# A change to a kernel

A Trainium2 kernel in Tile. Each change is traced through the code before it is run; then its result is given, and at the end why.

## The inputs

From the reference program:

~~~python
D_MODEL = 1024
BATCH = 1
SEQ = 512
DEPTH = 2
PLE_DIM = 256
HEAD_DIM = 64
DA_HEADS = 4
DA_V = 2 * HEAD_DIM
DA_QK = DA_HEADS * 2 * HEAD_DIM
DA_WIDTH = DA_HEADS * DA_V
MLA_HEADS = 8
MLA_NOPE = 64
MLA_ROPE = 32
MLA_V = 64
MLA_Q_RANK = 256
MLA_KV_RANK = 128
MLA_WIDTH = MLA_HEADS * MLA_V
SW_HEADS = 8
SW_KV_HEADS = 2
SW_GROUP = SW_HEADS // SW_KV_HEADS
SW_WINDOW = 128
SW_WIDTH = SW_HEADS * HEAD_DIM
N_BRANCHES = 3
REL_BUCKETS = 32
REL_MAX_DIST = 128
BIAS_HEADS = DA_HEADS + SW_HEADS
Q_BLOCK = 128
ROPE_THETA = 10000.0
EPS = 1e-6
NEG = -1e30
IN_SIZES = (DA_QK, DA_QK, DA_WIDTH, DA_WIDTH,
            MLA_Q_RANK, MLA_KV_RANK, MLA_ROPE, MLA_WIDTH,
            SW_HEADS * HEAD_DIM, SW_KV_HEADS * HEAD_DIM, SW_KV_HEADS * HEAD_DIM, SW_WIDTH,
            N_BRANCHES * D_MODEL)
IN_TOTAL = sum(IN_SIZES)
N_A_LAYERS = DEPTH // 2
N_B_LAYERS = DEPTH - N_A_LAYERS
RMS_EPS = 1e-6
RET_HEADS = D_MODEL // 256
RET_QK_DIM = D_MODEL // RET_HEADS
RET_CHUNK = 128
def setup_inputs(seed=0):
    out = dict(first_inputs(seed))
    for name, value in second_inputs(seed + 1).items():
        if name != "x":
            out[name + "_2"] = value
    return out
def setup_inputs(seed=0):
    import zlib
    import numpy as np
    out = dict(_drawn_inputs(seed))
    spreads = {}
    factors = {'mla_q_norm': 3.226,
     'sw_sinks': 3.552,
     'ret_gn_gain_2': 4.827,
     'kv_norm_2': 5.278,
     'norm_mix_post_2': 4.051,
     'norm_ffn_pre_2': 3.164,
     'norm_ffn_post_2': 4.727,
     'ffn_conv_b_2': 4.657}
    for name, (base, spread) in spreads.items():
        noise = np.random.default_rng([zlib.crc32(name.encode()), seed]).standard_normal(out[name].shape)
        drawn = base * np.exp(spread * noise) if base else spread * noise
        out[name] = __import__('jax').numpy.asarray(drawn.astype(out[name].dtype))
    for name, factor in factors.items():
        out[name] = (out[name] * factor).astype(out[name].dtype)
    return out
~~~

## The kernel

This version passes the check below. Parts that the changes do not touch are left out, as marked.

~~~python
import math
import heapq
import itertools
from contextlib import ExitStack
import numpy as np
import concourse.bass as bass
import concourse.tile as tile
from concourse import mybir
F32 = mybir.dt.float32
F32R = mybir.dt.float32r
I32 = mybir.dt.int32
AF = mybir.ActivationFunctionType
ALU = mybir.AluOpType
AX = mybir.AxisListType
S = 512
D = 1024
BIG = 1e30
EPS = 1e-6
DFF = 2816
SWAP16 = [(i + 16) % 32 for i in range(32)]
LAT = dict(
    ba=4000, ca=1300, fa=9000, pa=4000, bb=3800, cb=1500, fb=3000, pb=3000, bc=3000, cc=1300, fc=3000, pc=2500,
# ... lines 23 to 25 left out
PAIRS = np.concatenate([np.arange(64 * h, 64 * h + 64) for j in range(4) for h in (j, j + 4)])
# ... lines 27 to 53 left out
        for nm in ("w_br_a", "w_br_b", "w_br_c", "w_out", "w_ple_gate", "w_ple_proj"):
# ... lines 55 to 77 left out
ROWS = {
# ... lines 79 to 82 left out
KU = 4
def weight_plan():
    plan, off = {}, 0
    for key, parts in weight_slabs():
        nkt = ROWS[parts[0][0][0]] // 128
        cols = sum(len(c) for _, c in parts)
        units = []
        for k0 in range(0, nkt, KU):
            nk = min(KU, nkt - k0)
            units.append((off, k0, nk, cols))
            off += 128 * nk * cols
        plan[key] = units
    return plan, off
# ... lines 96 to 100 left out
        for (nm, l), cols in parts:
# ... lines 102 to 111 left out
def t5_bucket(n):
    n = np.maximum(n, 0)
    nf = np.maximum(n, 1).astype(np.float32)
    large = 16 + (np.log(nf / np.float32(16)) / np.float32(math.log(8.0)) * np.float32(16)).astype(np.int32)
    return np.where(n < 16, n, np.minimum(large, 31))
# ... lines 117 to 152 left out
SMALL = [
# ... lines 154 to 158 left out
    for nm in SMALL:
# ... lines 160 to 170 left out
    for nm, a in constants().items():
        arrays["c_" + nm] = np.ascontiguousarray(a)
    return arrays
class Units:
    def __init__(self, net, key, pool=None):
        self.net, self.key, self.pool = net, key, pool
        self.plan = net.plan[key]
        self.nkt = self.plan[-1][1] + self.plan[-1][2]
        self.cols = self.plan[0][3]
        self.scale = net.gain_cols(key, self.cols)
        self.t = {}
    def __getitem__(self, k):
        if k not in self.t:
# ... lines 184 to 188 left out
            raw = net.raw_p.tile([128, 1024], F32, tag="raw", name="raw")[:, 0:n * cols]
# ... lines 190 to 192 left out
            for i in range(n):
                hi = (self.pool or net.w_p).tile([128, 512], F32R, tag="whi", name="whi", bufs=8)[:, 0:cols]
                lo = (self.pool or net.w_p).tile([128, 512], F32R, tag="wlo", name="wlo", bufs=8)[:, 0:cols]
# ... lines 196 to 208 left out
class Net:
    def __init__(self, nc, tc, A, ctx):
        self.nc, self.tc, self.A, self.ctx = nc, tc, A, ctx
        self.plan, _ = weight_plan()
        pool = lambda name, bufs, **kw: ctx.enter_context(tc.tile_pool(name=name, bufs=bufs, **kw))
        self.per = pool("per", 1)
        self.raw_p = pool("raw", 2)
        self.w_p = pool("w", 8)
        self.ps = pool("ps", 1, space=bass.MemoryType.PSUM)
        self.dram = pool("dram", 1, space=bass.MemoryType.DRAM)
        self.sm = pool("sm", 3)
        self.hT = self.per.tile([128, 8, S], F32R, name="hThi")
        self.lT = self.per.tile([128, 8, S], F32R, name="hTlo")
        self.ident = self.per.tile([128, 128], F32, name="ident")
        nc.sync.dma_start(out=self.ident, in_=A["c_ident"])
        self.mhalf = self.per.tile([128, 4], F32, name="mhalf")
        nc.gpsimd.memset(self.mhalf, -0.5)
        self.gains = self.per.tile([128, 11, 8], F32, name="gains")
# ... lines 227 to 231 left out
    def gain_cols(self, key, cols):
        if key.startswith("dkq"):
            return [(0, 256, 6), (256, 512, 3)]
        for pre, g in (("dv", 6), ("up0", 4), ("up1", 5), ("rqk", 2), ("rv", 2), ("rg", 2)):
            if key.startswith(pre):
                return [(0, cols, g)]
        if key[:2] in ("qb", "kv"):
            return [(0, cols, (7 if key[0] == "q" else 9) + int(key[-1]))]
        if key[:-1] in ("av", "az", "aq", "ak", "b", "bz", "cq", "ckv", "cz") or key[0] == "g":
            return [(0, cols, int(key[1]) if key[0] == "g" else int(key[-1]))]
    def adv(self, ns):
        self.clock += ns
    def later(self, ns, fn, ev=None):
        self.seq += 1
        heapq.heappush(self.heap, (self.clock + ns, self.seq, fn, ev))
    def pop(self):
        due, _, fn, ev = heapq.heappop(self.heap)
        self.clock = max(self.clock, due)
        fn()
        if ev is not None:
            self.events.add(ev)
    def tick(self):
        while self.heap and self.heap[0][0] <= self.clock:
            self.pop()
    def need(self, *evs):
        for ev in evs:
            while ev not in self.events:
                self.pop()
    def drain(self):
        while self.heap:
            self.pop()
    def run(self, *gens):
        for g in gens:
            for _ in g:
                self.tick()
# ... lines 267 to 270 left out
        def done():
            fly[0] -= 1
# ... lines 273 to 284 left out
    def pool(self, name, bufs=1):
        return self.tc.tile_pool(name=name, bufs=bufs, reuse_waits="tile")
    def mm(self):
        return self.ps.tile([128, 512], F32, tag="mm", name="mm", bufs=4)
    def sc(self):
        return self.ps.tile([128, 512], F32, tag="sc", name="sc", bufs=3)
    def ob(self):
        return self.ps.tile([128, 512], F32, tag="ob", name="ob", bufs=1)
    def first(self):
        return self.per.tile([128, 4, 512], F32, tag="first", name="first", bufs=1)
    def small(self, n, tag, bufs=None):
        return self.sm.tile([128, n], F32, tag=tag, name=tag, bufs=bufs)
    def mm3(self, out, a, b, start, stop):
        mm = self.nc.tensor.matmul
        mm(out, a[0], b[0], start=start, stop=False)
        mm(out, a[0], b[1], start=False, stop=False)
        mm(out, a[1], b[0], start=False, stop=stop)
        self.adv(3 * (max(107.0, out.shape[1] / 2.4) + 2.5))
    def mm4(self, out, a, b, start=True, stop=True):
        self.nc.tensor.matmul(out, a, b, start=start, stop=stop)
        self.adv(max(216.0, 4 * out.shape[1] / 2.4))
    def tr(self, out, in_):
        self.nc.tensor.transpose(out, in_, self.ident)
        self.adv(110)
    def proj_n(self, key, x, evac, c0=0, c1=None, units=None, mode="pair", ready=None):
        u = units or Units(self, key)
        c1 = u.cols if c1 is None else c1
        groups = ((0, 1), (2, 3)) if mode == "pair" else ((0,), (1,), (2,), (3,))
        for grp in groups:
            if ready:
                self.need(*[ready + (b,) for b in grp])
            pss = [self.mm()[:, 0:c1 - c0] for _ in grp]
            for k in range(u.nkt):
                hi, lo = u[k]
                for b, ps in zip(grp, pss):
                    self.mm3(ps, x(k, b), (hi[:, c0:c1], lo[:, c0:c1]), k == 0, k == u.nkt - 1)
                    if k == u.nkt - 1:
                        evac(b, ps)
                yield
    def proj_n_long(self, key, x, evac, tail=6, ready=None, other=False):
# ... lines 325 to 333 left out
        for b in range(4):
# ... lines 335 to 337 left out
            evac(b, pss[b])
    def proj_t(self, key, x, evac, m0=0, m1=None, units=None, ready=None, halves=1):
        u = units or Units(self, key)
        m1 = u.cols if m1 is None else m1
        ms = list(range(m0, m1, 128))
        if halves == 2:
            groups = [(ms, 0, 256), (ms, 256, 512)]
        else:
            groups = [(ms[i:i + 2], 0, S) for i in range(0, len(ms), 2)]
        pss = {}
        for grp, ta, tb in groups:
            if ready:
                self.need(*[ready + (b,) for b in range(ta // 128, tb // 128)])
            for m in grp:
                if m not in pss:
                    pss[m] = self.mm()
            for k in range(u.nkt):
                hi, lo = u[k]
                for m in grp:
                    mc = min(128, m1 - m)
                    self.mm3(pss[m][0:mc, ta:tb], (hi[:, m:m + mc], lo[:, m:m + mc]), x(k, ta, tb),
                             k == 0, k == u.nkt - 1)
                    if k == u.nkt - 1 and tb == S:
                        evac((m - m0) // 128, pss[m][0:mc, :])
                yield
    @staticmethod
    def xn(pair):
        h, l = pair
        return lambda k, b: (h[:, k, 128 * b:128 * b + 128], l[:, k, 128 * b:128 * b + 128])
    @staticmethod
    def xt(pair):
        h, l = pair
        return lambda k, a, b: (h[:, k, a:b], l[:, k, a:b])
    def rstd(self, ssq, n, count, more=None):
        nc = self.nc
        a, y = self.small(n, f"rs_a{n}"), self.small(n, f"rs_y{n}")
        if more is None:
            nc.gpsimd.tensor_scalar(a, ssq, 1.0 / count, EPS, op0=ALU.mult, op1=ALU.add)
        else:
            nc.gpsimd.tensor_scalar(a, ssq, more, 1.0 / count, op0=ALU.add, op1=ALU.mult)
        nc.gpsimd.tensor_tensor(out=y, in0=a, in1=self.mhalf[:, 0:n], op=ALU.pow)
        return y
# ... lines 380 to 392 left out
    def to_hT(self, src, b, scale=None):
        for j in range(2):
            self.split_t(src[:, 512 * j:512 * j + 512], self.hT[:, 4 * j:4 * j + 4, 128 * b:128 * b + 128],
                         self.lT[:, 4 * j:4 * j + 4, 128 * b:128 * b + 128], scale=scale)
    def sumsq(self, src, junk, tag, bufs=None):
        s = self.small(1, tag, bufs)
        self.nc.scalar.activation(junk, src, AF.Square, accum_out=s)
        return s
    def norm_h(self, pool, x, hbufs=2):
        h = pool.tile([128, D], F32, tag="h", name="h", bufs=hbufs)
        r = self.rstd(self.sumsq(x, h, "ssq"), 1, D)
        self.nc.scalar.activation(h, x, AF.Copy, scale=r)
        return h
    def new_x(self, name):
        return [self.dram.tile([128, D], F32, name=f"{name}_{b}") for b in range(4)]
    def sq(self, ps, tag, bufs=None):
        junk = self.per.tile([128, 512], mybir.dt.bfloat16, tag="junk", name="junk", bufs=1)
        return self.sumsq(ps, junk, tag, bufs)
    def tail0(self, gain):
        m0 = self.first()
        gpost = self.per.tile([128, D], F32, tag="gpost", name="gpost", bufs=1)
        self.nc.sync.dma_start(out=gpost, in_=gain.partition_broadcast(128))
        ss = {}
        def ev(b, ps):
            ss[b] = self.sq(ps, "ss0", bufs=8)
            self.nc.vector.tensor_tensor(out=m0[:, b, :], in0=ps, in1=gpost[:, 0:512], op=ALU.mult)
            self.nc.gpsimd.tensor_scalar(ss[b], ss[b], D * EPS, None, op0=ALU.add)
        return (m0, ss, gpost), ev
    def tail1(self, P, half, gen, xs, xo, nxt, keep=None):
        nc = self.nc
        m0, ss, gpost = half
        def ev(b, ps):
            s1 = self.sq(ps, "ss1")
            xb = P.tile([128, D], F32, tag="xb", name="xb", bufs=2) if keep is None else keep[b]
            nc.gpsimd.dma_start(out=xb, in_=xs[b])
            r = self.rstd(s1, 1, D, ss[b])
            t = P.tile([128, 512], F32, tag="t", name="t", bufs=2)
            nc.vector.tensor_tensor(out=t, in0=ps, in1=gpost[:, 512:], op=ALU.mult)
            for src, c0 in ((m0[:, b, :], 0), (t, 512)):
                xv = xb[:, c0:c0 + 512]
                nc.vector.scalar_tensor_tensor(out=xv, in0=src, scalar=r, in1=xv, op0=ALU.mult, op1=ALU.add)
                if xo is not None:
                    nc.gpsimd.dma_start(out=xo[b][:, c0:c0 + 512], in_=xv)
            nxt(b, xb)
        self.run(gen(ev))
    def norm_next(self, P, ev, delay, hbufs=2):
        def f(b, x):
            h = self.norm_h(P, x, hbufs)
            self.later(delay, lambda: self.to_hT(h, b), ev=(ev, b))
        return f
    def first_n(self, key, ev, pool=None, units=None):
        t = self.first()
        self.run(self.proj_n(key, self.xn((self.hT, self.lT)), lambda b, ps: self.nc.scalar.copy(t[:, b, :], ps),
                             units=units or Units(self, key, pool), mode="tok", ready=(ev,)))
        return t
    def softmax_rows(self, ps, t, bias, nm, den, init=3 * BIG):
        nc = self.nc
        nc.vector.tensor_tensor_reduce(out=t, in0=ps, in1=bias, scale=1.0, scalar=init,
                                       op0=ALU.add, op1=ALU.min, accum_out=nm)
        nc.scalar.activation(t, t, AF.Exp, bias=nm, scale=-1.0, accum_out=den)
    def w4(self, P):
        return P.tile([128, 512], F32, tag="w4", name="w4", bufs=4)
    def st(self, P, bufs=4):
        return P.tile([128, 512], F32, tag="s", name="s", bufs=bufs)
    def copy(self, out, in_):
        self.flip ^= 1
        if self.flip:
            self.nc.scalar.copy(out, in_)
        else:
            self.nc.vector.tensor_copy(out, in_)
    def transposed(self, P, blocks):
        tp = self.sc()
        for j, t in enumerate(blocks):
            self.tr(tp[:, 128 * j:128 * j + 128], t)
        pt = self.w4(P)
        self.copy(pt[:, 0:128 * len(blocks)], tp[:, 0:128 * len(blocks)])
        return pt
    def pv_pair(self, o, n, pt, v):
        for kb in range(n):
            for s in range(2):
                self.nc.tensor.matmul(o[64 * s:64 * s + 64, :], v(s, kb), pt(s, kb), start=kb == 0, stop=kb == n - 1)
            self.adv(269)
    def finish_t(self, P, o, r, z, gh, gl, ev, delay):
        nc = self.nc
        m = r.shape[1]
        n = 128 * m
        wb, u = self.w4(P)[:, 0:n], self.w4(P)[:, 0:n]
        nc.scalar.activation(wb.rearrange("p (m s e) -> p m s e", m=m, s=2),
                             r.unsqueeze(3).to_broadcast([128, m, 2, 64]), AF.Copy)
        uv = u.rearrange("p (m t) -> p m t", m=m)
        nc.vector.tensor_tensor(out=uv, in0=o, in1=z, op=ALU.mult)
        def f():
            rb = self.sc()[:, 0:n]
            for j in range(m):
                self.tr(rb[:, 128 * j:128 * j + 128], wb[:, 128 * j:128 * j + 128])
            nc.vector.tensor_tensor(out=u, in0=rb, in1=u, op=ALU.mult)
            nc.scalar.activation(gh, uv, AF.Copy)
            nc.gpsimd.tensor_tensor(out=gl, in0=uv, in1=gh.bitcast(F32), op=ALU.subtract)
        self.later(delay, f, ev=ev)
    def biases(self, p):
        nc, A = self.nc, self.A
        tab = p.tile([32, 12], F32, name="tab")
        nc.sync.dma_start(out=tab, in_=A["rel_bias"])
        self.nb = []
        for nm, h0, n, w, c0 in (("da", 0, 4, 512, 0), ("sw", 4, 8, 128, 128)):
            oh = p.tile([32, w], F32, name=f"oh{nm}")
            nc.sync.dma_start(out=oh, in_=A[f"c_oh_{nm}"])
            len_ = 640 if nm == "da" else 384
            v = p.tile([128, n, len_], F32, name=f"v{nm}")
            nc.gpsimd.memset(v, BIG)
            per = 512 // w
            for j in range(0, n, per):
                ps = self.mm()
                for i in range(per):
                    self.mm4(ps[:, w * i:w * i + w], tab[:, h0 + j + i:h0 + j + i + 1].to_broadcast([32, 128]), oh)
                nc.vector.tensor_scalar(v[:, j:j + per, c0:c0 + w], ps.rearrange("p (h c) -> p h c", h=per), -1.0, None,
                                        op0=ALU.mult)
            row = len_ + 1
            d = self.dram.tile([n, 128 * row], F32, name=f"nb{nm}")
            ap = d[:, :]
            nc.gpsimd.dma_start(out=bass.AP(ap.tensor, ap.offset, [[row, 128], [128 * row, n], [1, len_]]), in_=v)
            self.nb.append(bass.AP(ap.tensor, ap.offset + 127, [[len_, 128], [128 * row, n], [1, len_ - 128]]))
    def setup_rope(self, pool):
        nc, A = self.nc, self.A
        cs = pool.tile([128, S], F32, name="ropec")
        sn = pool.tile([128, S], F32, name="ropes")
        with self.pool("rsetup") as p:
            pi = p.tile([128, S], I32, name="pi")
            nc.sync.dma_start(out=pi, in_=A["positions"].rearrange("o s -> (o s)").partition_broadcast(128))
            iv = p.tile([128, 1], F32, name="iv")
            sg = p.tile([128, 1], F32, name="sg")
            nc.sync.dma_start(out=iv, in_=A["c_invf"])
            nc.sync.dma_start(out=sg, in_=A["c_sgn"])
            ang = p.tile([128, S], F32, name="ang")
            nc.vector.tensor_copy(ang, pi)
            nc.vector.tensor_scalar(ang, ang, iv, None, op0=ALU.mult)
            k = p.tile([128, S], F32, name="k")
            r = p.tile([128, S], F32, name="r")
            RND = 12582912.0
            nc.vector.tensor_scalar(k, ang, 1.0 / (2 * math.pi), RND, op0=ALU.mult, op1=ALU.add)
            nc.vector.tensor_scalar(k, k, RND, None, op0=ALU.subtract)
            rest, cur = 2 * math.pi, ang
            for bits in (5, 13, 21, None):
                part = rest if bits is None else math.floor(rest * 2 ** bits) / 2 ** bits
                rest -= part
                nc.vector.scalar_tensor_tensor(out=r, in0=k, scalar=-part, in1=cur, op0=ALU.mult, op1=ALU.add)
                cur = r
            lim = 3.1415925
            t = p.tile([128, S], F32, name="t")
            nc.vector.tensor_scalar(t, r, lim, -lim, op0=ALU.min, op1=ALU.max)
            nc.scalar.activation(sn, t, AF.Sin)
            nc.vector.tensor_scalar(sn, sn, sg, None, op0=ALU.mult)
            t2 = p.tile([128, S], F32, name="t2")
            nc.vector.tensor_scalar(t2, r, math.pi / 2, -2 * math.pi, op0=ALU.is_gt, op1=ALU.mult)
            nc.vector.scalar_tensor_tensor(out=t2, in0=r, scalar=math.pi / 2, in1=t2, op0=ALU.add, op1=ALU.add)
            nc.vector.tensor_scalar(t2, t2, lim, -lim, op0=ALU.min, op1=ALU.max)
            nc.scalar.activation(cs, t2, AF.Sin)
        return cs, sn
    def lam(self, P, l):
        nc = self.nc
        lam_init = 0.8 - 0.6 * math.exp(-0.3 * l)
        lamt = P.tile([128, 256], F32, name="lamt")
        nc.sync.dma_start(out=lamt, in_=self.A["da_lambda"][l].rearrange("a d -> (a d)").partition_broadcast(128))
        lp = P.tile([128, 2, 64], F32, name="lp")
# ... lines 557 to 564 left out
        return nlam
    def silu2(self, ps, out, P):
        th = self.w4(P)
        self.nc.scalar.activation(th, ps, AF.Tanh, scale=0.5)
        self.nc.vector.scalar_tensor_tensor(out=out, in0=th, scalar=1.0, in1=ps, op0=ALU.add, op1=ALU.mult)
    def gate(self, l, j, s, P):
        sig = P.tile([128, 4, 512], F32, tag="sig", name="sig", bufs=2)
        g = self.proj_n(f"g{l}_{2 * j + s}", self.xn((self.hT, self.lT)),
                        lambda b, ps: self.nc.scalar.activation(sig[:, b, :], ps, AF.Tanh, scale=0.5))
        return sig, g
    def branch(self, l, j, s, sig, pair, y, mode="pair", ready=None):
        nc = self.nc
        def ev(b, ps):
            yv = y[:, b, 512 * s:512 * s + 512]
            if j == 0:
                nc.vector.scalar_tensor_tensor(out=yv, in0=sig[:, b, :], scalar=1.0, in1=ps, op0=ALU.add, op1=ALU.mult)
            else:
                nc.vector.scalar_tensor_tensor(out=sig[:, b, :], in0=sig[:, b, :], scalar=1.0, in1=ps,
                                               op0=ALU.add, op1=ALU.mult)
                nc.gpsimd.tensor_tensor(out=yv, in0=yv, in1=sig[:, b, :], op=ALU.add)
            if j == 2 and s == 1:
                self.later(LAT["y"], lambda: self.to_hT(y[:, b, :], b, scale=0.25), ev=(f"y{l}", b))
        return self.proj_n(f"w_br_{'abc'[j]}{l}_{s}", self.xn(pair), ev, mode=mode, ready=ready)
    def finish_a(self, g, r, z, pair, i, ev):
        nc = self.nc
        gv = g.rearrange("p (h e) -> p h e", h=4)
        nc.vector.tensor_tensor(out=gv, in0=gv, in1=r.unsqueeze(2).to_broadcast([128, 4, 128]), op=ALU.mult)
        nc.gpsimd.tensor_tensor(out=g, in0=g, in1=z, op=ALU.mult)
        gh, gl = pair
        self.later(LAT["fa"], lambda: self.split_t(g, gh[:, :, 128 * i:128 * i + 128], gl[:, :, 128 * i:128 * i + 128]),
                   ev=ev)
    def start(self, xs):
        nc = self.nc
        with self.pool("n0") as P:
            self.biases(P)
            u = Units(self, "av0")
            x, h = [], []
            for b in range(4):
                x.append(P.tile([128, D], F32, name=f"x{b}"))
                nc.sync.dma_start(out=x[b], in_=xs[b])
                if b < 2:
                    u[4 * b], u[4 * b + 2]
            for b in range(4):
                h.append(self.norm_h(P, x[b], 4))
                self.later(3000 * b, lambda b=b: self.to_hT(h[b], b), ev=("h0", b))
            return self.first_n("av0", "h0", units=u)
    def block1(self, l, rope, v):
        nc, A = self.nc, self.A
        h = (self.hT, self.lT)
        hn, ht = self.xn(h), self.xt(h)
        lam_init = 0.8 - 0.6 * math.exp(-0.3 * l)
        with self.pool(f"lam{l}") as P:
            nlam = self.lam(P, l)
        stack = ExitStack()
        P = stack.enter_context(self.pool(f"att{l}"))
        qk = lambda shape: P.tile(shape, F32, tag="qk", name="qk", bufs=4)
        vt = self.first
        zt = lambda: P.tile([128, 4, 512], F32, tag="z", name="z", bufs=1)
        gt = lambda: tuple(P.tile([128, 4, 512], F32R, tag=t, name=t, bufs=1) for t in ("gh", "gl"))
        def bias_t(src, n, heads=1):
            t = P.tile([128, 2048], F32, tag="bias", name="bias", bufs=1)[:, 0:n]
            t = t.rearrange("p (h c) -> p h c", h=heads) if heads > 1 else t
            nc.sync.dma_start(out=t, in_=src)
            return t
        gsub = P.tile([128, 128], F32, name="gsub")
        nc.sync.dma_start(out=gsub, in_=A["da_subln"][l].partition_broadcast(128))
        nc.vector.tensor_scalar(gsub, gsub, 1.0 - lam_init, None, op0=ALU.mult)
        sink = self.small(8, "sink", 2)
        nc.sync.dma_start(out=sink, in_=A["sw_sinks"][l].partition_broadcast(128))
        nsink = self.small(8, "nsink", 2)
        nc.vector.tensor_scalar(nsink, sink, -1.0, None, op0=ALU.mult)
        q, k = qk([128, 4, 512]), qk([128, 4, 512])
        self.run(self.proj_t(f"aq{l}", ht, lambda m, ps: nc.scalar.mul(q[:, m, :], ps, -0.125)))
        self.run(self.proj_t(f"ak{l}", ht, lambda m, ps: nc.scalar.copy(k[:, m, :], ps)))
        z = zt()
        def ev_az(b, ps):
            self.silu2(ps, z[:, b, :], P)
            zv = z[:, b, :].rearrange("p (h e) -> p h e", h=4)
            nc.gpsimd.tensor_tensor(out=zv, in0=zv, in1=gsub.unsqueeze(1).to_broadcast([128, 4, 128]), op=ALU.mult)
        self.run(self.proj_n(f"az{l}", hn, ev_az))
        nb = bias_t(self.nb[0], 2048, 4)
# ... lines 646 to 650 left out
                items.append(self.item_a(P, q, k, v, z, nb, nlam, ga, i, hd, hold, f"ga{l}"))
        lat = P.tile([128, 6, 512], F32R, tag="y", name="lat", bufs=1)
        bh, bl = lat[:, 0:3], lat[:, 3:6]
        krt = P.tile([128, 512], F32, name="krt")
        cs, sn = rope
        def ev_b(b, ps):
            g = self.w4(P)
            ss = self.small(2, "ss2")
            nc.scalar.activation(g[:, 0:256], ps[:, 0:256], AF.Square, accum_out=ss[:, 0:1])
            nc.scalar.activation(g[:, 256:384], ps[:, 256:384], AF.Square, accum_out=ss[:, 1:2])
            nc.vector.tensor_scalar(ss[:, 1:2], ss[:, 1:2], 2.0, None, op0=ALU.mult)
            r = self.rstd(ss, 2, 256)
            nc.scalar.activation(g[:, 0:256], ps[:, 0:256], AF.Copy, scale=r[:, 0:1])
            nc.scalar.activation(g[:, 256:384], ps[:, 256:384], AF.Copy, scale=r[:, 1:2])
            nc.vector.tensor_copy(g[:, 384:416], ps[:, 384:416])
            def tr():
                tp = self.sc()
                tok = slice(128 * b, 128 * b + 128)
                for j in range(3):
                    self.tr(tp[:, 128 * j:128 * j + 128], g[:, 128 * j:128 * j + 128])
                self.tr(tp[0:32, 384:512], g[:, 384:416])
                tv = tp[:, 0:384].rearrange("p (j t) -> p j t", j=3)
                nc.scalar.activation(bh[:, :, tok], tv, AF.Copy)
                nc.vector.tensor_tensor(out=bl[:, :, tok], in0=tv, in1=bh[:, :, tok].bitcast(F32), op=ALU.subtract)
                t1, t2 = [self.w4(P)[0:32, 0:128] for _ in range(2)]
                nc.vector.tensor_tensor(out=t1, in0=tp[0:32, 384:512], in1=cs[0:32, tok], op=ALU.mult)
                nc.vector.stream_shuffle(t2, tp[0:32, 384:512], SWAP16)
                nc.gpsimd.tensor_tensor(out=t2, in0=t2, in1=sn[0:32, tok], op=ALU.mult)
                nc.gpsimd.tensor_tensor(out=krt[64:96, tok], in0=t1, in1=t2, op=ALU.add)
            self.later(LAT["lat"], tr, ev=(f"lat{l}", b))
        def fill_a():
            yield from self.proj_n(f"b{l}", hn, ev_b)
            for s in range(2):
                sig, g = self.gate(l, 0, s, P)
                sigs.append(sig)
                yield from g
# ... lines 687 to 690 left out
        v = vt()
        kv = (bh[:, 2:3], bl[:, 2:3])
        self.run(self.proj_n(f"kvv{l}", self.xn(kv), lambda b, ps: self.copy(v[:, b, :], ps)))
        qh, kh = [qk([128, 4, 512]), qk([128, 4, 512])], [qk([128, 4, 512]), qk([128, 4, 512])]
        bt, kvt = self.xt((bh, bl)), self.xt(kv)
        def ev_nope(dst, eng):
            def f(m, ps):
                for s in range(2):
                    d = dst[m // 2][0:64, 2 * (m % 2) + s, :]
                    if eng:
                        nc.vector.tensor_copy(d, ps[64 * s:64 * s + 64, :])
                    else:
                        nc.scalar.copy(d, ps[64 * s:64 * s + 64, :])
            return f
        def ev_rope(m, ps):
            t, sh = self.w4(P), self.w4(P)
            nc.vector.stream_shuffle(sh, ps, SWAP16)
            nc.vector.tensor_tensor(out=t, in0=ps, in1=cs, op=ALU.mult)
            nc.gpsimd.tensor_tensor(out=sh, in0=sh, in1=sn, op=ALU.mult)
            for hd in range(4):
                pr = slice(32 * hd, 32 * hd + 32)
                nc.vector.tensor_tensor(out=qh[m][64:96, hd, :], in0=t[pr], in1=sh[pr], op=ALU.add)
        self.run(self.proj_t(f"qbn{l}", bt, ev_nope(qh, 0)))
        self.run(self.proj_t(f"qbr{l}", bt, ev_rope))
        self.run(self.proj_t(f"kvk{l}", kvt, ev_nope(kh, 1)))
        for hf in range(2):
            nc.gpsimd.tensor_copy(kh[hf][64:96, :, :], krt[64:96].unsqueeze(1).to_broadcast([32, 4, 512]))
        z = zt()
        self.run(self.proj_t(f"bz{l}", ht, lambda m, ps: self.silu2(ps, z[:, m, :], P)))
        y = P.tile([128, 4, D], F32, tag="y", name="y", bufs=1)
        self.need(*[(f"ga{l}", i) for i in range(4)])
        causal = bias_t(A["c_causal"], 512)
        self.run(self.branch(l, 0, 0, sigs[0], ga, y), self.branch(l, 0, 1, sigs[1], ga, y))
        gb = gt()
        items = []
        for hf in range(2):
            for i in range(4):
                hold = {}
                for hp in range(2):
                    items.append(self.item_b(P, qh[hf], kh[hf], v, z, causal, gb, hf, i, hp, hold, f"gb{l}"))
        sigs = []
        def fill_b():
            for s in range(2):
                sig, g = self.gate(l, 1, s, P)
                sigs.append(sig)
                yield from g
        rest = self.mix(items, fill_b(), pace=LAT["pb"])
        self.run(rest)
        v = vt()
        q, k = qk([128, 4, 512]), qk([128, 512])
        self.run(self.proj_t(f"cq{l}", ht, lambda m, ps: nc.scalar.mul(q[:, m, :], ps, -0.125)))
        def ev_ckv(b, ps):
            t = self.w4(P)
            nc.vector.tensor_copy(t[:, 0:128], ps[:, 0:128])
            nc.scalar.copy(v[:, b, 0:128], ps[:, 128:256])
            def f():
                tp = self.sc()[:, 0:128]
                self.tr(tp, t[:, 0:128])
                nc.vector.tensor_copy(k[:, 128 * b:128 * b + 128], tp)
            self.later(LAT["ck"], f, ev=(f"ck{l}", b))
# ... lines 751 to 764 left out
        def fill_c():
            for s in range(2):
                sig, g = self.gate(l, 2, s, P)
                sigs.append(sig)
                yield from g
# ... lines 770 to 773 left out
        self.run(self.branch(l, 2, 1, sigs[1], gc, y, mode="tok"))
# ... lines 775 to 778 left out
    def item_a(self, P, q, k, v, z, nb, nlam, pair, i, hd, hold, ev):
        nc = self.nc
        n = i + 1
        w = 128 * n
        def A(done):
            nm, den = self.small(2, "nm"), self.small(2, "den")
            e = []
            for m in range(2):
                ps = self.sc()[:, 0:w]
                pr = slice(64 * m, 64 * m + 64)
                self.mm4(ps, q[pr, hd, 128 * i:128 * i + 128], k[pr, hd, 0:w])
                t = self.st(P)[:, 0:w]
                self.softmax_rows(ps, t, nb[:, hd, 512 - w:], nm[:, m:m + 1], den[:, m:m + 1])
                e.append(t)
            r = self.small(2, "rden")
            nc.vector.reciprocal(r, den)
            nc.vector.tensor_tensor(out=r[:, 1:2], in0=r[:, 1:2], in1=nlam, op=ALU.mult)
            nc.vector.tensor_scalar(e[1], e[1], r[:, 1:2], None, op0=ALU.mult)
            nc.vector.scalar_tensor_tensor(out=e[0], in0=e[0], scalar=r[:, 0:1], in1=e[1], op0=ALU.mult, op1=ALU.add)
            def B():
                pt = self.transposed(P, [e[0][:, 128 * j:128 * j + 128] for j in range(n)])
                def C():
                    if hd == 0:
                        hold["o"] = self.ob()
                    o = hold["o"]
                    for kb in range(n):
                        self.mm4(o[:, 128 * hd:128 * hd + 128], pt[:, 128 * kb:128 * kb + 128],
                                 v[:, kb, 128 * hd:128 * hd + 128], kb == 0, kb == n - 1)
                    if hd == 3:
                        oc, sq = self.w4(P), self.w4(P)
                        nc.scalar.copy(oc, o)
                        nc.scalar.activation(sq, oc, AF.Square)
                        ss = self.small(4, "ss4")
                        nc.vector.tensor_reduce(out=ss, in_=sq.rearrange("p (h e) -> p h e", h=4), axis=AX.X, op=ALU.add)
                        self.finish_a(g=oc, r=self.rstd(ss, 4, 128), z=z[:, i, :], pair=pair, i=i, ev=(ev, i))
                    done()
                self.later(LAT["ca"], C)
            self.later(LAT["ba"] + 400 * i, B)
        return A
    def item_b(self, P, q, k, v, z, causal, pair, hf, i, hp, hold, ev):
        nc = self.nc
        n = i + 1
# ... lines 821 to 895 left out
    def block1_tail(self, l, half, xs, xo, nev, nxt_first):
        nc, A = self.nc, self.A
        hn = self.xn((self.hT, self.lT))
        with self.pool(f"tail{l}") as P:
            ph = P.tile([128, 2, 512], F32R, name="ph")
            pl = P.tile([128, 2, 512], F32R, name="pl")
            for b in range(4):
                pt = P.tile([128, 256], F32, tag="pt", name="pt", bufs=4)
# ... lines 904 to 906 left out
            x1 = [P.tile([128, D], F32, name=f"x1_{b}") for b in range(4)]
            def nxt(b, x):
                self.later(LAT["x1"], lambda: self.to_hT(x, b), ev=(f"x1{l}", b))
            self.tail1(P, half, lambda ev: self.proj_n(f"w_out{l}_1", hn, ev, mode="tok"), xs, None, nxt, keep=x1)
            self.need(*[(f"p{l}", b) for b in range(4)])
            pn = self.xn((ph, pl))
            pp = [P.tile([128, 4, 512], F32, name=f"pp{s}") for s in range(2)]
            for s in range(2):
                self.run(self.proj_n(f"w_ple_proj{l}_{s}", pn, lambda b, ps: nc.scalar.mul(pp[s][:, b, :], ps, 0.5)))
            def ev(s):
                def f(b, ps):
                    th = P.tile([128, 512], F32, tag="th", name="th", bufs=2)
                    nc.scalar.activation(th, ps, AF.Tanh, scale=0.5)
                    nc.vector.scalar_tensor_tensor(out=th, in0=th, scalar=1.0, in1=pp[s][:, b, :],
                                                   op0=ALU.add, op1=ALU.mult)
                    xv = x1[b][:, 512 * s:512 * s + 512]
                    nc.vector.tensor_tensor(out=xv, in0=xv, in1=th, op=ALU.add)
                    if s == 1:
                        nc.gpsimd.dma_start(out=xo[b], in_=x1[b])
                        if nev is not None:
                            self.norm_next(P, nev, LAT["nl"])(b, x1[b])
                return f
            self.run(self.proj_n(f"w_ple_gate{l}_0", hn, ev(0), ready=(f"x1{l}",)))
            self.run(self.proj_n(f"w_ple_gate{l}_1", hn, ev(1), mode="tok"))
            if nxt_first is not None:
                return self.first_n(nxt_first, nev, pool=P)
    def retention(self, v0, xs, xo):
        nc, A = self.nc, self.A
        h = (self.hT, self.lT)
        hn, ht = self.xn(h), self.xt(h)
        outer = ExitStack()
        Y = outer.enter_context(self.pool("retY"))
        yh = Y.tile([128, 16, 512], F32R, name="yh")
        yl = Y.tile([128, 16, 512], F32R, name="yl")
        with self.pool("ret") as P:
            rc = P.tile([128, 512], F32, name="rc")
            rs = P.tile([128, 512], F32, name="rs")
            nc.sync.dma_start(out=rc, in_=A["c_rcos"])
            nc.sync.dma_start(out=rs, in_=A["c_rsin"])
            vs, qks = {0: v0}, {}
            def g_qk(hd):
                t = qks[hd] = P.tile([128, 4, 512], F32, tag="rqk", name="rqk", bufs=2)
                pair = {}
                def ev(m, ps):
                    pair[m] = ps
                    if m % 2:
                        a, b = pair[m - 1], ps
                        w = [self.w4(P) for _ in range(2)]
                        nc.vector.tensor_tensor(out=t[:, m - 1, :], in0=a, in1=rc, op=ALU.mult)
                        nc.vector.tensor_tensor(out=w[0], in0=b, in1=rs, op=ALU.mult)
                        nc.vector.tensor_tensor(out=t[:, m, :], in0=b, in1=rc, op=ALU.mult)
                        nc.vector.tensor_tensor(out=w[1], in0=a, in1=rs, op=ALU.mult)
                        nc.gpsimd.tensor_tensor(out=t[:, m - 1, :], in0=t[:, m - 1, :], in1=w[0], op=ALU.subtract)
                        nc.gpsimd.tensor_tensor(out=t[:, m, :], in0=t[:, m, :], in1=w[1], op=ALU.add)
                return self.proj_t(f"rqk{hd}", ht, ev)
            def g_v(hd):
                t = P.tile([128, 4, 512], F32, tag="rv", name="rv", bufs=1) if hd % 2 else self.first()
                vs[hd] = t
                return self.proj_n(f"rv{hd}", hn, lambda b, ps: nc.scalar.copy(t[:, b, :], ps))
            xy = self.xn((yh, yl))
            self.run(g_qk(0))
            for hd in range(4):
                sg = P.tile([128, 4, 512], F32, tag="sgg", name="sgg", bufs=1)
                gng = P.tile([128, 512], F32, tag="gng", name="gng", bufs=1)
                nc.sync.dma_start(out=gng, in_=A["ret_gn_gain_2"][0, 512 * hd:512 * hd + 512].partition_broadcast(128))
                dec = P.tile([128, 512], F32, tag="dec", name="dec", bufs=2)
                nc.sync.dma_start(out=dec, in_=A["c_decay"][:, hd, :])
                def ev_g(b, ps):
                    nc.scalar.activation(sg[:, b, :], ps, AF.Silu)
                    nc.gpsimd.tensor_tensor(out=sg[:, b, :], in0=sg[:, b, :], in1=gng, op=ALU.mult)
                self.run(self.proj_n(f"rg{hd}", hn, ev_g))
                pt = P.tile([128, 1280], F32, tag="rpt", name="rpt", bufs=1)
                items = [self.item_r(P, qks[hd], vs[hd], sg, dec, pt, (yh, yl), hd, i) for i in range(4)]
                def fill(hd=hd):
                    yield from g_v(hd + 1)
                    yield from g_qk(hd + 1)
# ... lines 983 to 993 left out
        return f
    def item_r(self, P, qk, v, sg, dec, pt, pair, hd, i):
        nc = self.nc
        off = (0, 512, 896, 1152)
# ... lines 998 to 1023 left out
    def first_t(self, key, ev, pool=None):
        t = self.first()
        self.run(self.proj_t(key, self.xt((self.hT, self.lT)), lambda m, ps: self.copy(t[:, m, :], ps),
                             units=Units(self, key, pool), ready=(ev,), halves=2))
        return t
    def ffn(self, l, first, xs, xo, nxt_first):
        nc, A = self.nc, self.A
        outer = ExitStack()
        Q = outer.enter_context(self.pool(f"act{l}"))
        ah = Q.tile([128, 22, 512], F32R, name="ah")
        al = Q.tile([128, 22, 512], F32R, name="al")
        ht = self.xt((self.hT, self.lT))
        with self.pool(f"up{l}") as P:
            cw = P.tile([128, 4, 22], F32, name="cw")
            nc.sync.dma_start(out=cw, in_=A["conv"][l])
            def act(g, v, j):
                c = P.tile([128, 512], F32, tag="c", name="c", bufs=3)
                nc.scalar.activation(c, g, AF.Identity, scale=cw[:, 2, j:j + 1], bias=cw[:, 3, j:j + 1])
                for d in (1, 2):
                    nc.vector.scalar_tensor_tensor(out=c[:, d:], in0=g[:, 0:512 - d], scalar=cw[:, 2 - d, j:j + 1],
                                                   in1=c[:, d:], op0=ALU.mult, op1=ALU.add)
                nc.scalar.activation(c, c, AF.Gelu_apprx_tanh)
                a = P.tile([128, 512], F32, tag="a", name="a", bufs=3)
                nc.vector.tensor_tensor(out=a, in0=c, in1=v, op=ALU.mult)
                nc.scalar.activation(ah[:, j, :], a, AF.Copy)
                nc.gpsimd.tensor_tensor(out=al[:, j, :], in0=a, in1=ah[:, j, :].bitcast(F32), op=ALU.subtract)
# ... lines 1050 to 1053 left out
                def ev(m, ps):
                    g[m] = ps
                    if m % 2:
                        act(g[m - 1], ps, 2 * s + m // 2)
# ... lines 1058 to 1070 left out
    def rotary(self, P, src, m, kT, qT, perm):
        nc = self.nc
        cos, sin = self.dtab
        sh, t = self.w4(P), self.w4(P)
        nc.vector.stream_shuffle(sh, src, [i + 8 if i < 8 else i - 8 if i < 16 else i for i in range(32)])
        nc.vector.tensor_tensor(out=t, in0=src, in1=cos, op=ALU.mult)
        nc.gpsimd.tensor_tensor(out=sh, in0=sh, in1=sin, op=ALU.mult)
        dst = (kT if m < 2 else qT)[:, m % 2, :]
        if perm:
            dst, sh, t = (dst.rearrange("p (c l) -> p c l", c=4), sh.rearrange("p (l c) -> p c l", c=4),
                          t.rearrange("p (l c) -> p c l", c=4))
        nc.gpsimd.tensor_tensor(out=dst, in0=sh, in1=t, op=ALU.add)
    def dilated(self, kq0, xs, xo):
        nc, A = self.nc, self.A
        outer = ExitStack()
        O = outer.enter_context(self.pool("dilO"))
        oh = O.tile([128, 8, 512], F32R, name="oh")
        ol = O.tile([128, 8, 512], F32R, name="ol")
        with self.pool("dil") as P:
            band = P.tile([128, 256], F32, name="band")
            nc.sync.dma_start(out=band, in_=A["c_band"])
            cau2 = P.tile([128, 128], F32, name="cau2")
# ... lines 1093 to 1095 left out
            for nm in ("c_dcos", "c_dsin"):
                t = P.tile([128, 512], F32, name=nm)
# ... lines 1098 to 1101 left out
            def per(k, b):
                return tuple(x[:, k, :].rearrange("p (l c) -> p c l", c=4)[:, b, :] for x in h)
            order = [(0, g) for g in (0, 1, 2)] + [(qt, g) for qt in (1, 2, 3) for g in (1, 2, 0)]
            sets, stats = {}, {}
            def new_set(qt, g):
                t = [P.tile([128, 2, 512], F32, tag=tag, name=tag, bufs=2) for tag in ("kT", "qT", "dv")]
                sets[qt, g] = t[0], t[1], t[2].rearrange("p a (b e) -> p (a b) e", e=256)
                return sets[qt, g]
            def g_v(qt, g, v):
                return self.proj_n(f"dv{qt}_{g}", nat if g == 0 else per, lambda b, ps: self.copy(v[:, b, :], ps))
            def g_set(qt, g):
                kT, qT, v = new_set(qt, g)
                yield from self.proj_t(f"dkq{qt}_{g}", ht, lambda m, ps: self.rotary(P, ps, m, kT, qT, g > 0))
                yield from g_v(qt, g, v)
# ... lines 1116 to 1122 left out
            for n, (qt, g) in enumerate(order):
                if g < 2:
                    stats[qt, g] = P.tile([128, 4, 8 if g == 0 else 16], F32, tag=f"st{g}", name=f"st{g}", bufs=2)
                st = stats[qt, min(g, 1)]
                st = st[:, :, 8:16] if g == 2 else st[:, :, 0:8]
                o = P.tile([128, 2, 512], F32, tag=f"OT{g}", name=f"OT{g}", bufs=2)
# ... lines 1129 to 1201 left out
    def natural(self, P, s, qt):
        d = self.dram.tile([512, 16], F32, name=f"dm{qt}")
        self.nc.gpsimd.dma_start(out=d.rearrange("(l c) e -> l c e", c=4), in_=s)
        r = P.tile([128, 4, 16], F32, tag="sN", name="sN", bufs=2)
        self.nc.gpsimd.dma_start(out=r, in_=d.rearrange("(b p) e -> p b e", p=128))
        return r
    def merge(self, P, qt, outs, s0, s12, pair):
        nc = self.nc
        small = lambda tag: P.tile([128, 4, 4], F32, tag=tag, name=tag, bufs=2)
        nm = small("mg_nm")
# ... lines 1212 to 1215 left out
        ws = P.tile([128, 3, 4, 4], F32, tag="mg_w", name="mg_w", bufs=2)
# ... lines 1217 to 1226 left out
        oh, ol = pair
        def spread(m, g):
            w = P.tile([128, 512], F32, tag="wb", name="wb", bufs=3)
            nc.scalar.activation(w.rearrange("p (i s e) -> p i s e", i=4, s=2),
                                 ws[:, g, :, 2 * m:2 * m + 2].unsqueeze(3).to_broadcast([128, 4, 2, 64]), AF.Copy)
            self.later(LAT["sd"], lambda: part(m, g, w), ev=("do", qt, m) if g == 2 else None)
        def part(m, g, w):
            rb = self.sc()
            for i in range(4):
                self.tr(rb[:, 128 * i:128 * i + 128], w[:, 128 * i:128 * i + 128])
            a = outs[g][:, m, :]
            tt(out=a, in0=rb, in1=a, op=ALU.mult)
            if g:
                nc.gpsimd.tensor_tensor(out=outs[0][:, m, :], in0=outs[0][:, m, :], in1=a, op=ALU.add)
            if g == 2:
                a = outs[0][:, m, :]
                nc.scalar.activation(oh[:, 2 * qt + m, :], a, AF.Copy)
                tt(out=ol[:, 2 * qt + m, :], in0=a, in1=oh[:, 2 * qt + m, :].bitcast(F32), op=ALU.subtract)
# ... lines 1245 to 1247 left out
def input_blocks(A):
    x = A["x"]
    return [x[0, 128 * b:128 * b + 128, :] for b in range(4)]
def build(nc, tc, A, out_blocks, parts=None):
# ... lines 1252 to 1286 left out
def kernel(**inputs):
# ... lines 1288 to 1292 left out
    for name, a in arrays.items():
        aps[name] = nc.dram_tensor(f"in_{name}", a.shape, mybir.dt.from_np(a.dtype), kind="ExternalInput").ap()
    out = nc.dram_tensor("out_0", (1, S, D), F32, kind="ExternalOutput").ap()
# ... lines 1296 to 1300 left out
~~~

## The check

Each version is built for the chip and then run in the instruction-level simulator with its race detector on. The run must end, and the outputs must be finite and agree with the reference within bounds. A version can fail by a data race, a semaphore race, a deadlock, NaN or inf, wrong values, a read of memory that it has not written, or a refusal by the build. The simulator fills memory that was never written with NaN and refuses most reads of bytes that still belong to an earlier tile. Tile gives a tile its slot at its first write; tiles of one tag take their slots in the order in which the code first writes them, while other ready work may be reordered; a deadlock over slots is found when the kernel is built. The race detector takes semaphore waits and drains, with what follows from them, as order. Queue order serves between TensorE's matmuls and transposes, except in the row-tile case below; on another engine it does not order a compute instruction's write after an earlier compute instruction's read, whatever the distance. It also counts as data races, when nothing orders them, two engines on one PSUM bank and 32-partition quadrant, reads included; two matmuls from different row tiles of one tiling mode into one bank and quadrant; and two Pool instructions in which different Q7 cores both read or both write the same 16 partitions, the cores being counted from each operand's start partition. A wait on an engine's compute instruction covers its earlier compute instructions. Most reads of SBUF or PSUM bytes last written under another tensor's name are refused, padding included.

## Change 1, to the kernel above

~~~diff
--- before.py
+++ after.py
@@ -424,7 +424,7 @@
         def ev(b, ps):
             s1 = self.sq(ps, "ss1")
             xb = P.tile([128, D], F32, tag="xb", name="xb", bufs=2) if keep is None else keep[b]
-            nc.gpsimd.dma_start(out=xb, in_=xs[b])
+            nc.sync.dma_start(out=xb, in_=xs[b])
             r = self.rstd(s1, 1, D, ss[b])
             t = P.tile([128, 512], F32, tag="t", name="t", bufs=2)
             nc.vector.tensor_tensor(out=t, in0=ps, in1=gpost[:, 512:], op=ALU.mult)
@@ -432,7 +432,7 @@
                 xv = xb[:, c0:c0 + 512]
                 nc.vector.scalar_tensor_tensor(out=xv, in0=src, scalar=r, in1=xv, op0=ALU.mult, op1=ALU.add)
                 if xo is not None:
-                    nc.gpsimd.dma_start(out=xo[b][:, c0:c0 + 512], in_=xv)
+                    nc.sync.dma_start(out=xo[b][:, c0:c0 + 512], in_=xv)
             nxt(b, xb)
         self.run(gen(ev))
     def norm_next(self, P, ev, delay, hbufs=2):
@@ -489,20 +489,22 @@
             nc.scalar.activation(gh, uv, AF.Copy)
             nc.gpsimd.tensor_tensor(out=gl, in0=uv, in1=gh.bitcast(F32), op=ALU.subtract)
         self.later(delay, f, ev=ev)
-    def biases(self, p):
+    def bias_inputs(self, p):
         nc, A = self.nc, self.A
-        tab = p.tile([32, 12], F32, name="tab")
-        nc.sync.dma_start(out=tab, in_=A["rel_bias"])
+        t = [p.tile([32, n], F32, name=f"bi{n}") for n in (12, 512, 128)]
+        for a, nm in zip(t, ("rel_bias", "c_oh_da", "c_oh_sw")):
+            nc.sync.dma_start(out=a, in_=A[nm])
+        return t
+    def biases(self, p, tab, ohd, ohs):
+        nc = self.nc
         self.nb = []
-        for nm, h0, n, w, c0 in (("da", 0, 4, 512, 0), ("sw", 4, 8, 128, 128)):
-            oh = p.tile([32, w], F32, name=f"oh{nm}")
-            nc.sync.dma_start(out=oh, in_=A[f"c_oh_{nm}"])
+        for nm, h0, n, w, c0, oh in (("da", 0, 4, 512, 0, ohd), ("sw", 4, 8, 128, 128, ohs)):
             len_ = 640 if nm == "da" else 384
             v = p.tile([128, n, len_], F32, name=f"v{nm}")
             nc.gpsimd.memset(v, BIG)
             per = 512 // w
             for j in range(0, n, per):
-                ps = self.mm()
+                ps = self.mm() if h0 else self.sc() if j < 3 else self.ob()
                 for i in range(per):
                     self.mm4(ps[:, w * i:w * i + w], tab[:, h0 + j + i:h0 + j + i + 1].to_broadcast([32, 128]), oh)
                 nc.vector.tensor_scalar(v[:, j:j + per, c0:c0 + w], ps.rearrange("p (h c) -> p h c", h=per), -1.0, None,
@@ -510,7 +512,7 @@
             row = len_ + 1
             d = self.dram.tile([n, 128 * row], F32, name=f"nb{nm}")
             ap = d[:, :]
-            nc.gpsimd.dma_start(out=bass.AP(ap.tensor, ap.offset, [[row, 128], [128 * row, n], [1, len_]]), in_=v)
+            nc.sync.dma_start(out=bass.AP(ap.tensor, ap.offset, [[row, 128], [128 * row, n], [1, len_]]), in_=v)
             self.nb.append(bass.AP(ap.tensor, ap.offset + 127, [[len_, 128], [128 * row, n], [1, len_ - 128]]))
     def setup_rope(self, pool):
         nc, A = self.nc, self.A
@@ -596,16 +598,18 @@
     def start(self, xs):
         nc = self.nc
         with self.pool("n0") as P:
-            self.biases(P)
+            tab = self.bias_inputs(P)
             u = Units(self, "av0")
             x, h = [], []
             for b in range(4):
                 x.append(P.tile([128, D], F32, name=f"x{b}"))
                 nc.sync.dma_start(out=x[b], in_=xs[b])
-                if b < 2:
-                    u[4 * b], u[4 * b + 2]
+                u[2 * b]
+                if b:
+                    h.append(self.norm_h(P, x[b - 1], 4))
+            h.append(self.norm_h(P, x[3], 4))
+            self.biases(P, *tab)
             for b in range(4):
-                h.append(self.norm_h(P, x[b], 4))
                 self.later(3000 * b, lambda b=b: self.to_hT(h[b], b), ev=("h0", b))
             return self.first_n("av0", "h0", units=u)
     def block1(self, l, rope, v):
@@ -711,12 +715,14 @@
                 pr = slice(32 * hd, 32 * hd + 32)
                 nc.vector.tensor_tensor(out=qh[m][64:96, hd, :], in0=t[pr], in1=sh[pr], op=ALU.add)
         self.run(self.proj_t(f"qbn{l}", bt, ev_nope(qh, 0)))
+        z = zt()
+        gz = self.proj_t(f"bz{l}", ht, lambda m, ps: self.silu2(ps, z[:, m, :], P))
+        self.run(itertools.islice(gz, 8))
         self.run(self.proj_t(f"qbr{l}", bt, ev_rope))
+        self.run(gz)
         self.run(self.proj_t(f"kvk{l}", kvt, ev_nope(kh, 1)))
         for hf in range(2):
             nc.gpsimd.tensor_copy(kh[hf][64:96, :, :], krt[64:96].unsqueeze(1).to_broadcast([32, 4, 512]))
-        z = zt()
-        self.run(self.proj_t(f"bz{l}", ht, lambda m, ps: self.silu2(ps, z[:, m, :], P)))
         y = P.tile([128, 4, D], F32, tag="y", name="y", bufs=1)
         self.need(*[(f"ga{l}", i) for i in range(4)])
         causal = bias_t(A["c_causal"], 512)
@@ -922,7 +928,7 @@
                     xv = x1[b][:, 512 * s:512 * s + 512]
                     nc.vector.tensor_tensor(out=xv, in0=xv, in1=th, op=ALU.add)
                     if s == 1:
-                        nc.gpsimd.dma_start(out=xo[b], in_=x1[b])
+                        nc.sync.dma_start(out=xo[b], in_=x1[b])
                         if nev is not None:
                             self.norm_next(P, nev, LAT["nl"])(b, x1[b])
                 return f
~~~

### Trace

1. The hunks in order.
 - `tail1`: the load of `xb` and the two half stores to `xo[b]` move from the Pool queue to SP.
 - `bias_inputs`: three SBUF tiles, `bi12`, `bi512` and `bi128`, each on 32 partitions, loaded from `rel_bias`, `c_oh_da` and `c_oh_sw`.
 - `biases`: takes those tiles. Its PSUM comes from `sc` (da, j = 0, 1, 2), `ob` (da, j = 3) and `mm` (sw). The skewed store goes to SP.
 - `start`: `u[2 * b]` once per trip, norms issued one block late, `biases` after them.
 - `block1`: `z = zt()` and the `bz` projection move up. Eight steps of `gz` run, then all of `qbr`, then the rest of `gz`. Tags: `z`, `mm`, `whi`, `wlo`, `raw`, `w4`.
 - `block1_tail`: the store `xo[b]` from `x1[b]` goes to SP.

2. `tail1`. Is the SP queue legal, and is the order kept? Source and destination are F32, with no cast, accumulate or transpose, so the Trainium skill's DMA page permits SP. The load writes `xb`, then `scalar_tensor_tensor` reads and writes `xv`, then the store reads `xv`. Each is a tile dependency that gets its semaphore. With `keep`, `x1[b]` is written whole by the load before use. Closed.

3. `bias_inputs`. The shapes are [32,12], [32,512] and [32,128], which match the old `tab`, `ohda` and `ohsw`, for the same bytes as before. The list comprehension gives distinct names through `name=f"bi{n}"`. If the tag came from the variable instead, would three tiles share a slot of `self.pool("n0")` with bufs 1? The code elsewhere builds lists such as `x1 = [P.tile([128, D], F32, name=f"x1_{b}") for b in range(4)]` from a pool of bufs 1 and uses all four at once, so the name separates them.

4. `biases`, PSUM. For da, w = 512 and per = 1, so j = 0, 1, 2 take the three `sc` slots and j = 3 the `ob` slot. For sw, `h0` is 4 and w = 128, per = 4, so j = 0 and 4 take `mm`. Each is a [128, 512] F32 tile, one 2 KiB bank, and 4 + 3 + 1 = 8 banks. Each bank is read by one `tensor_scalar` and then freed. The four sw matmuls in one bank each have start and stop in one instruction and disjoint columns, with nothing to accumulate afterwards, so clearing the bits harms nothing. The lhs is [32,128] and the rhs [32,w], as before.

5. The skewed store: row = len_ + 1, partition step `row`, inner run `len_`, in a DRAM tile [n, 128 * row]. The da access ends at 127·641 + 640 < 128·641. `self.nb` reads start at 127 with step `len_`: 127 + 127·640 + 511 = 81918, inside 82048, and every address lies in a written run exactly as before, since only the queue changed.

6. `start`. Does `u[2 * b]` still load everything? `raw` is [128, 1024] and is cut to `n * cols`. With cols 512, n is at most 2, so keys 0, 2, 4, 6 cover k = 0..7. Before, b = 0 gave 0 and 2, b = 1 gave 4 and 6. Now b = 0..3 gives 0, 2, 4, 6, the same set. Norms: b = 1, 2, 3 append x[0], x[1], x[2], then x[3] is appended; `h` has four entries, with tag `h` at bufs 4. The later calls use h[0..3]. Closed.

7. `block1`, tag `z`, bufs 1. Does the new `z` claim the slot while a pending closure of `item_a` still has to read the old one? The old z is read in `C` when `hd == 3`. The same `C` reads old `v`, whose tag `first` also has bufs 1 and is overwritten by the `kvv` evacuation before the new z. Since that was already sound, every `C` has been traced by then. The early z passes.

8. `itertools.islice(gz, 8)`. `bz` is 512 columns wide (z takes m = 0..3) over 1024 rows, as `ht` has 8 k tiles, so nkt = 8. `proj_t` makes groups [0,128] and [256,384]. Step k = 7 evacuates both before its yield, so eight steps finish group one exactly, and no PSUM tile is left half summed.

9. What stays held at that point? Inside `gz`, `u = Units(self, key)` keeps `self.t`. The test `if k not in self.t` makes group two reuse the tiles of group one. Each k owns one `whi` and one `wlo`, allocated with `bufs=8`. With k = 0..7, all eight slots of `whi` and all eight of `wlo` belong to `bz`, and group two reads each one again.

10. Now `qbr` runs to completion in the trace. It makes its own `Units`. Its x is the q latent of 256 rows, nkt = 2, so it writes `whi` tiles nine and ten (and the same for `wlo`). Tile nine needs a slot freed by a `bz` tile. A release waits on all accessors, and the first `bz` tile is last read by group two's k = 0 matmul, traced after `qbr`.

11. Could the scheduler hoist group two of `gz` ahead of the blocked `qbr` matmuls? Its weights are ready. But it writes two new `mm` tiles, and `qbr` asks for its own two `mm` tiles earlier in the code. Tiles of one tag are first written in code order, so group two's `mm` tiles cannot be written before `qbr`'s. `qbr`'s first `mm` write needs `qbr`'s k = 0 weights, hence a `whi` slot, hence group two's matmul. The cycle is closed. The four `mm` slots give no way out, since the order and not the count binds.

12. Could a left-out line of `__getitem__` evict? Its body is partly left out. The printed lines show a cache keyed by k and an 8-slot tag. Before the change `bz` ran both groups with no other `Units` between, so 8 slots were enough.

13. `block1_tail`'s store on SP: F32 to F32, ordered by tile dependencies behind the `tensor_tensor` add. Closed.

14. The faults ranked: only the `gz` split around `qbr` stands, and it holds on every schedule. A build-time deadlock over the `whi`/`wlo` slots is expected, before any simulation. The remaining doubt is the unseen part of `Units.__getitem__`.

Verdict before the run: it deadlocks (chance of passing: 6 in 100).

### Result

The version deadlocked.

~~~text
DeadlockException: Deadlock detected!
Tile gpost_10092 (needed by I-10093, InstDMACopy from kernel.py::414) is waiting for a slot of tag 'gpost' (without tag= or offset=, a tile's tag is its name) of pool 'per' (bufs=1); all of that tag's slots are held by gpost_4691.
Tile bias_3660 (needed by I-3661, InstDMACopy from kernel.py::631) is waiting for a slot of tag 'bias' (without tag= or offset=, a tile's tag is its name) of pool 'att0' (bufs=1); all of that tag's slots are held by bias_2194.
Tile whi_2067 (needed by I-2069, InstActivation from kernel.py::204) is waiting for a slot of tag 'whi' (without tag= or offset=, a tile's tag is its name) of pool 'w' (bufs=8); all of that tag's slots are held by whi_1971, whi_1975, whi_1993, whi_1997, whi_2015, whi_2019, whi_2037, whi_2041.
Tile raw_2198 (needed by I-2199, InstDMACopy from kernel.py::192) is waiting for a slot of tag 'raw' (without tag= or offset=, a tile's tag is its name) of pool 'raw' (bufs=2); all of that tag's slots are held by raw_2065, raw_2163.
If the tiles on a line above must be live at the same time, raise bufs= for their tag or give some of them another tag.
  line 1302, in kernel: with tile.TileContext(nc) as tc:
~~~

## Trying a fix

Steps 9 to 11 found this fault: whi_2067 is the write that `qbr` is refused, and the eight holders whi_1971 to whi_2041 are the `bz` weights kept for group two. The repair must end that hold before `qbr`; separate `Units` per half do so.

~~~diff
--- before.py
+++ after.py
@@ -717,8 +717,9 @@
         self.run(self.proj_t(f"qbn{l}", bt, ev_nope(qh, 0)))
         z = zt()
-        gz = self.proj_t(f"bz{l}", ht, lambda m, ps: self.silu2(ps, z[:, m, :], P))
-        self.run(itertools.islice(gz, 8))
+        gz = lambda m0: self.proj_t(f"bz{l}", ht, lambda m, ps: self.silu2(ps, z[:, m0 // 128 + m, :], P),
+                                    m0=m0, m1=m0 + 256)
+        self.run(gz(0))
         self.run(self.proj_t(f"qbr{l}", bt, ev_rope))
-        self.run(gz)
+        self.run(gz(256))
         self.run(self.proj_t(f"kvk{l}", kvt, ev_nope(kh, 1)))
         for hf in range(2):
~~~

The first half's last reads of its eight `whi` and `wlo` tiles now precede `qbr` in the code, so every later weight tile finds a slot. The second half reloads the weights and writes z rows 2 and 3 through the `m0` offset. New traffic passes through `raw`, but no tile count grows. The remaining risk is an order over `w4` or the early `z` claim, or a fault elsewhere in the change that the deadlock hid; both look small. Chance of passing: 88 in 100.

The patched version passed the check.

The run confirms that the deadlock is gone, and no second fault showed; the patched version was not run on a chip. The patch cures the fault and keeps `qbr` between the halves of `bz`, but gives up loading the `bz` weights once. "no tile count grows" is false: the second `Units` writes eight more `whi` tiles, eight more `wlo` tiles and the `raw` tiles that feed them; only the number held at once does not grow. "must end that hold" is too strong: a pool of its own for `qbr` is another place, untested.

## Why change 1 failed

Tiles of one tag are first written in code order, and a slot is freed after the last use of its tile. The first part of this rule comes with the check; the slot counts come from the code and the message. Before the change `bz` ran whole, with no other `Units` between its groups. The `raw`, `bias` and `gpost` lines are likely the same blockage further on.

On a chip. The build stops while the instructions are being ordered, so no program exists and nothing reaches a chip.

The trace in hindsight. Steps 8 to 11 decided it, and they hold. Step 7 closed on "Since that was already sound", which rests on the left-out lines around `mix`; the message lists no wait on tag `z`, and the patched version keeps the early `z = zt()` and passes. The doubt of step 12, eviction in the partly left-out `__getitem__`, is answered by the message, in which all slots of the tag were still held. No second fault showed.

To carry over. When a projection is split so that another runs between its groups, count the weight tiles its cache still holds, with those that the other must hold at once, against `bufs`; where they do not fit, check whether the later group could run first given any fixed order on its engine (`manual_schedule`) and the code order of every tag that it writes, here its PSUM tag.
